# A change to a kernel

A Trainium2 kernel in Tile. Each change is traced through the code before it is run; then its result is given, and at the end why.

## The inputs

From the reference program:

~~~python
D_MODEL = 1024
BATCH = 1
SEQ = 512
DEPTH = 2
DEC_BATCH = 8
DEC_SEQ = 8
PAST_LEN = 2048
PAGE_SIZE = 128
RET_HEADS = 8
RET_DK = 64
RET_DV = 128
RET_CHUNK = 128
SWA_HEADS = 8
SWA_KV_HEADS = 2
SWA_GROUP = SWA_HEADS // SWA_KV_HEADS
SWA_HD = 64
WINDOW = 128
MEM_HEADS = 4
MEM_HD = 128
N_MEM = 256
D_FF = 4 * D_MODEL
ROPE_THETA = 10000.0
LN_EPS = 1e-5
GN_EPS = 1e-5
ALPHA = (2 * DEPTH) ** 0.25
BETA = (8 * DEPTH) ** -0.25
RET_QK_W = RET_HEADS * RET_DK
RET_V_W = RET_HEADS * RET_DV
SWA_Q_W = SWA_HEADS * SWA_HD
SWA_KV_W = SWA_KV_HEADS * SWA_HD
MEM_W = MEM_HEADS * MEM_HD
IN_WIDTHS = (RET_QK_W, RET_QK_W, RET_V_W, RET_V_W, SWA_Q_W, SWA_KV_W, SWA_KV_W, MEM_W, D_MODEL, D_MODEL, D_MODEL)
IN_IS_VALUE = (False, False, True, False, False, False, True, False, False, False, False)
IN_W = sum(IN_WIDTHS)
IN_OFFSETS = [int(o) for o in np.cumsum(IN_WIDTHS)[:-1]]
kernel_name = 'hybrid_retention_sinkswa_memxattn_step'
F32 = jnp.float32
~~~

The reference program's inputs, by name, type and shape:

~~~text
x_prompt: float32 [1, 512, 1024]
x_sample: float32 [8, 8, 1024]
state_ret: float32 [2, 8, 8, 64, 128]
cache_swa_k: float32 [2, 8, 128, 2, 64]
cache_swa_v: float32 [2, 8, 128, 2, 64]
cache_mem_k: float32 [2, 8, 256, 4, 128]
cache_mem_v: float32 [2, 8, 256, 4, 128]
mem_prompt: float32 [1, 256, 1024]
w_in: float32 [2, 1024, 7424]
w_br_ret: float32 [2, 1024, 1024]
w_br_swa: float32 [2, 512, 1024]
w_br_mem: float32 [2, 512, 1024]
w_out: float32 [2, 1024, 1024]
w_mem_kv: float32 [2, 1024, 1024]
attn_sinks: float32 [2, 8]
ret_gn_g: float32 [2, 8, 128]
ln1_g: float32 [2, 1024]
ln1_b: float32 [2, 1024]
w_up: float32 [2, 1024, 4096]
w_down: float32 [2, 4096, 1024]
ln2_g: float32 [2, 1024]
ln2_b: float32 [2, 1024]
~~~

## The kernel

This version passes the check below. Parts that the changes do not touch are left out, as marked.

~~~python
import numpy as np
import concourse.bass as bass
import concourse.bacc as bacc
import concourse.tile as tile
from concourse import mybir
from concourse.bass_utils import run_bass_kernel_spmd
F32 = mybir.dt.float32
F32R = mybir.dt.float32r
I32 = mybir.dt.int32
AF = mybir.ActivationFunctionType
ALU = mybir.AluOpType
AX = mybir.AxisListType
PSUM = bass.MemoryType.PSUM
DRAM = bass.MemoryType.DRAM
P = 128
D = 1024
SEQ = 512
DEPTH = 2
NB = 8
NT = 8
PAST = 2048
EPS = 1e-5
ALPHA = (2 * DEPTH) ** 0.25
NG = {"A": 256, "B": 320}
OFF = {"A": 0, "B": 256}
TOK = SEQ + NB * NT
UNITS = 154
SKEW_WO = 8
SKEW_UP = 8
LOOK = 24.0
EARLY = 0.6
EARLY_PE = -0.9
LEAD = 4.0
DN_SKEW = 7
START = 3
UPB = 2
STEP = 2
FAST = ((0, "A"), (0, "B"), (16, "A"), (16, "B"))
FAST_S = FAST
WARM = 8
XFROM = 5
XFLEX = True
XLANE = 2
N_A = 25
N_B = 15
SHUF = [(i + 16) % 32 for i in range(32)]
NEG = -1.0e30
COLS = dict(zip(
    ("rq", "rk", "rv", "rg", "sq", "sk", "sv", "mq", "gr", "gs", "gm"),
    (0, 512, 1024, 2048, 3072, 3584, 3712, 3840, 4352, 5376, 6400)))
def head_perm():
    n = np.arange(64)
    q, r = n // 32, n % 32
    return np.where(r < 16, q * 16 + r, 32 + q * 16 + (r - 16))
def gammas():
    return 1.0 - np.exp2(-5.0 - np.arange(8, dtype=np.float64))
def unit_order():
    o = [("mk", m) for m in range(4)] + [("mv", i) for i in range(4)]
    for p in range(4):
        o += [("rk", p), ("rq", p), ("rv", p, 0), ("rv", p, 1), ("rg", 2 * p), ("rg", 2 * p + 1)]
    o += [("sv", 0), ("sk", 0)] + [("sq", m) for m in range(4)]
    for m in range(8):
        o += [("gr", m), ("br", m)]
    o += [("mq", m) for m in range(4)]
    for g, b in (("gs", "bs"), ("gm", "bm")):
        for i in range(4):
# ... lines 67 to 71 left out
def pack_weights(w_in, w_br_ret, w_br_swa, w_br_mem, w_out, w_mem_kv, w_up, w_down):
# ... lines 73 to 77 left out
    def full(w, cols):
        return w[:, cols].reshape(8, P, P).transpose(1, 0, 2)
    def half(w, i):
        a = w[:, i * 256:(i + 1) * 256].reshape(4, P, 2, P)
        return a.transpose(1, 2, 0, 3).reshape(P, 8, P)
    for l in range(DEPTH):
        wb_swa = w_br_swa[l][swa_rows]
        for u, key in enumerate(order):
            k, m = key[0], key[1]
            if k in ("rq", "rk"):
# ... lines 88 to 92 left out
            elif k == "sk":
                v = full(w_in[l], COLS[k] + np.concatenate([perm, 64 + perm]))
            elif k in ("sv", "rg", "mq", "gr", "gs", "gm"):
                v = full(w_in[l], COLS[k] + m * P + np.arange(P))
            elif k == "rv":
# ... lines 98 to 100 left out
                v = a.transpose(1, 0, 2).reshape(P, 8, P)
            elif k == "mk":
                v = full(w_mem_kv[l], m * P + np.arange(P))
            elif k == "mv":
                a = w_mem_kv[l][m * 256:(m + 1) * 256, 512:].reshape(2, P, 512)
                v = a.transpose(1, 0, 2).reshape(P, 8, P)
# ... lines 107 to 120 left out
def make_consts():
# ... lines 122 to 125 left out
    pos = np.concatenate([np.arange(SEQ), np.tile(PAST + np.arange(NT), NB)]).astype(np.float32)
# ... lines 127 to 134 left out
    rope = np.stack([np.tile(cosT, (2, 1)), np.tile(sinT, (2, 1))], 1).astype(np.float32)
# ... lines 136 to 174 left out
    c["mm"] = np.tile(mm.reshape(1, 128).astype(np.float64), (P, 1))
    off, parts, o = {}, [], 0
# ... lines 177 to 181 left out
def mm_us(n):
    return n / 2400.0 + 0.0025
# ... lines 184 to 210 left out
def dn_skew(l):
    return 8 if l == DEPTH - 1 else DN_SKEW
class Clock:
    HOP = 0.15
    def __init__(self):
        self.te = dict.fromkeys(("tensor", "vector", "scalar", "gpsimd", "sync", "dma"), 0.0)
        self.mem = {}
    @property
    def now(self):
        return self.te["tensor"]
    @staticmethod
    def span(ap):
        step, rows = ap.ap[0]
        lo, p0 = ap.offset % step, ap.offset // step
        return lo, lo + sum((n - 1) * abs(st) for st, n in ap.ap[1:]) + 1, p0, p0 + rows
    def last(self, ap, kinds, eng=None):
        lo, hi, p0, p1 = self.span(ap)
        t = 0.0
        for l, h, q0, q1, kind, end, e in self.mem.get(ap.tensor.name, ()):
            if kind in kinds and l < hi and lo < h and q0 < p1 and p0 < q1:
                t = max(t, end if e == eng and (kind == "r" or eng == "tensor") else end + self.HOP)
        return t
    def note(self, ap, kind, end, eng):
        lo, hi, p0, p1 = self.span(ap)
        m = self.mem.setdefault(ap.tensor.name, [])
        if kind == "w":
            m[:] = [x for x in m if not (lo <= x[0] and x[1] <= hi and p0 <= x[2] and x[3] <= p1)]
        else:
            m[:] = [x for x in m if x[4] == "w" or x[6] != eng or x[:4] != (lo, hi, p0, p1)]
        m.append((lo, hi, p0, p1, kind, end, eng))
    def ready(self, aps):
        return max(self.last(a, "w") for a in aps)
    def free(self, name):
        return max((x[5] for x in self.mem.get(name, ())), default=0.0) + self.HOP
# ... lines 245 to 281 left out
    def __init__(self, eng, name, clock):
        self.eng, self.name, self.clock = eng, name, clock
    def __getattr__(self, fn):
        f = getattr(self.eng, fn)
        if fn == "preload_act_table_set":
            return f
        def timed(*a, **kw):
            r = f(*a, **kw)
            aps = [x for x in list(a) + [v for k, v in kw.items() if k != "accum_out"] if hasattr(x, "free_size")]
            local = [x for x in aps if x.space != DRAM]
            if local:
                self.clock.op(self.name, fn, local[0], local[1:], kw, aps[0].space == DRAM)
            return r
        return timed
class Engines:
    def __init__(self, nc, clock):
        for k in ("tensor", "vector", "scalar", "gpsimd", "sync"):
            setattr(self, k, Timed(getattr(nc, k), k, clock))
# ... lines 300 to 302 left out
    def __init__(self, clock):
        self.t = 0.0
        self.clock = clock
        self.gens = []
        self.tick = None
        self.late = []
    def add(self, gen, lane=0):
        self.gens.append([gen, self.clock.now, lane])
        self.gens.sort(key=lambda r: r[2])
    def later(self, fn, wait, *aps):
        self.late.append((self.t + wait, fn, aps))
    def flush(self, upto=None):
        due = [x for x in self.late if upto is None or x[0] <= upto or self.ok(x[2])]
        self.late = [x for x in self.late if x not in due]
        for _, f, _ in due:
            f()
    def ok(self, cond):
        if isinstance(cond, float):
            return cond <= self.clock.now
        return self.clock.ready(cond) - (EARLY_PE if isinstance(cond, Pe) else EARLY) <= self.clock.now
# ... lines 323 to 338 left out
    def step(self, rec):
        try:
            v = next(rec[0])
            rec[1] = self.clock.now + v if isinstance(v, float) else v
        except StopIteration:
            self.gens.remove(rec)
    def finish(self, gen):
        for rec in list(self.gens):
            while rec[0] is gen and rec in self.gens:
                self.step(rec)
    def drain(self):
        self.flush()
        while self.gens:
            busy = set()
            for rec in list(self.gens):
                if rec[2] in busy:
                    continue
                busy.add(rec[2])
                self.step(rec)
class Builder:
    def __init__(self, nc, tc, I, O, coff, pools):
        self.tc, self.I, self.O, self.coff = tc, I, O, coff
        self.clock = Clock()
        self.nc = Engines(nc, self.clock)
        self.sb, self.ps, self.dr = pools
        self.n = 0
        self.fill = Filler(self.clock)
# ... lines 366 to 373 left out
        self.fill.tick = self.tick
    def tile(self, shape, dt=F32, tag="A", bufs=None):
        self.n += 1
        bufs = bufs or {"A": N_A, "B": N_B}[tag]
        return self.sb.tile(shape, dt, tag=tag, name=f"{tag}{self.n}", bufs=bufs)
    def dram(self, shape):
        self.n += 1
        return self.dr.tile(shape, F32, tag=f"d{self.n}", name=f"d{self.n}", bufs=1)
    def bank(self, tag):
        self.n += 1
        t = self.ps.tile([P, 512], F32, tag=tag, name=f"p{tag}{self.n}", bufs={"g": 3, "a": 5}[tag])
        if tag == "g":
            self.banks.append(t.tensor.name)
            if len(self.banks) > 3:
                te = self.clock.te
                te["tensor"] = max(te["tensor"], self.clock.free(self.banks[-4]))
        return t
    def u(self, n=320):
        return self.tile([P, 320], tag="u", bufs=5)[:, :n]
    def tt(self):
        return self.tile([P, 320], tag="t", bufs=4)
    def small(self, n, tag):
        return self.tile([P, n], tag=tag, bufs=2)
    def warm(self):
        self.qz = self.tile([P, 2, 320], tag="qz", bufs=1)
        for e in range(2):
            self.nc.vector.memset(self.qz[:, e], 0.0)
        ps = self.bank("a")
        for _ in range(WARM):
            self.nc.tensor.matmul(ps[:, 0:128], lhsT=self.qz[:, 0, 0:128], rhs=self.qz[:, 0, 0:128], start=True,
                                  stop=True)
        t = self.small(2, "rr")
        self.nc.scalar.activation(t, self.qz[:, 0, 0:2], AF.Exp)
    def consts(self):
        self.ones = self.tile([P, P], F32R, tag="ones", bufs=1)
        t = self.u(P)
        self.nc.vector.memset(t, 1.0 / D)
        self.nc.scalar.copy(self.ones, t)
        w = self.I["cst"].shape[1]
        self.cst = self.tile([P, w], tag="cst", bufs=1)
        self.rope = self.tile([P, 2, TOK], tag="rope", bufs=1)
        self.par = self.tile([P, DEPTH, 52], tag="par", bufs=1)
    def c(self, name, rows=P):
        a, b = self.coff[name]
        return self.cst[:rows, a:b]
    def soonest(self, choices, *ins):
        c = self.clock
        t = max([c.now] + [c.ready((i,)) for i in ins])
        return getattr(self.nc, min(choices, key=lambda x: max(c.te[x[0]], t) + x[1])[0])
    def pick(self, *ins, bias=0.0):
        n = ins[0].free_size()
        return self.soonest((("vector", 0.068 + n / 960.0 + bias), ("gpsimd", 0.15 + n / 480.0)), *ins)
    def rounded(self, hi, src):
        n = src.free_size()
        e = self.soonest((("scalar", 0.094 + n / 1200.0), ("vector", 0.2 + n / 1920.0)), src)
        (e.copy if e is self.nc.scalar else e.tensor_copy)(hi, src)
    def split_into(self, hi, lo, src, flexible=False):
        if flexible:
            self.rounded(hi, src)
        else:
            self.nc.scalar.copy(hi, src)
        e = self.pick(hi) if flexible else self.nc.vector
        e.tensor_tensor(lo, src, hi.bitcast(F32), ALU.subtract)
    def fetch(self, u):
        self.raw[u] = self.tile([P, 8, P], tag="A")
        self.nc.sync.dma_start(self.raw[u], self.I["wall"][u])
        if u >= XFROM:
            next(self.between, lambda: None)()
    def split(self, u):
# ... lines 443 to 451 left out
        hi = self.tile([P, 8, P], F32R)
        lo = self.tile([P, 8, P], F32R, tag=tl)
        self.split_into(hi, lo, raw, True)
        self.w[u] = (hi, lo)
    def tick(self):
        n, u = len(self.use), self.split_next
        if u >= n or u - self.done > self.cap or self.use[u] > self.fill.t + LOOK:
            return
        c = self.clock
        urgent = self.use[u] < self.fill.t + LEAD
        if urgent or c.te["scalar"] < c.now + 0.3 and (u not in self.raw or c.ready((self.raw[u],)) < c.now):
            self.feed()
    def feed(self):
        while self.dma_next <= min(self.split_next + 2, len(self.use) - 1):
            self.fetch(self.dma_next)
            self.dma_next += 1
        self.split(self.split_next)
        self.split_next += 1
    def run(self, steps, cap=3):
        self.cap = cap
        last = {}
        for i, (units, *_) in enumerate(steps):
            for u in units:
                last[u] = i
        for i, (units, fn, tick) in enumerate(steps):
            while units and self.split_next <= max(units):
                self.feed()
            fn()
            for u in units:
                if last[u] == i:
                    self.done = max(self.done, u)
                    self.w.pop(u, None)
            if tick:
                self.fill.advance(tick)
    def gemm(self, ps, u, slots, xs):
        hi, lo = self.w[u]
        mm = self.nc.tensor.matmul
        n = len(slots)
        cols = ps.shape[1]
        for i, s in enumerate(slots):
            xh, xl = xs(i)
            mm(ps, lhsT=hi[:, s, :], rhs=xh, start=(i == 0), stop=False)
            mm(ps, lhsT=lo[:, s, :], rhs=xh, start=False, stop=False)
            mm(ps, lhsT=hi[:, s, :], rhs=xl, start=False, stop=(i == n - 1))
            if i % 2 and i < n - 1:
                self.fill.advance(6 * mm_us(cols))
    def mstep(self, u, g, X, evac, slots=range(8), base=0):
        n = NG[g]
        def fn():
            ps = self.bank("g")[:, :n]
            self.gemm(ps, u, list(slots), lambda i: (X[g]["h"][i // 4][:, i % 4, :], X[g]["l"][i // 4][:, i % 4, :]))
            evac(g, ps)
        return ([u], fn, 6 * mm_us(n))
    def both(self, u, X, evac, slots=range(8)):
        return [self.mstep(u, g, X, evac, slots) for g in "AB"]
    def pair_tiles(self, dt=F32):
        return {"A": self.tile([P, 4, 256], dt, tag="A"), "B": self.tile([P, 4, 320], dt, tag="B")}
    def feat_tiles(self, nt):
        r = {}
        for g in "AB":
            r[g] = {"h": [], "l": []}
            for k in "hl":
                for j in range(nt):
                    r[g][k].append(self.tile([P, 4, NG[g]], F32R, tag=g))
        return r
    def load_x(self, X):
        sync = self.nc.sync
        raws = []
        def part(g, j):
            raw = self.tile([P, 4, NG[g]], tag=g)
            sync.dma_start(raw, self.I["xT"][:, 4 * j:4 * j + 4, OFF[g]:OFF[g] + NG[g]])
            raws.append((g, raw))
        def const(*names):
            for k in names:
                sync.dma_start(getattr(self, k), self.I[k])
        todo = [lambda: part("A", 0), lambda: part("A", 1), lambda: const("cst"), lambda: part("B", 0),
                lambda: part("B", 1), lambda: const("rope", "par")]
        def split():
            for i in range(4):
                while i >= len(raws):
                    yield 0.5
                g, raw = raws[i]
                yield (raw,)
                X.setdefault(g, {"h": [], "l": []})
                h = self.tile([P, 4, NG[g]], F32R, tag=g)
                lo = self.tile([P, 4, NG[g]], F32R, tag=g)
                self.split_into(h, lo, raw, XFLEX)
                X[g]["h"].append(h)
                X[g]["l"].append(lo)
        self.between = iter(todo)
        return split()
    def load_mem(self, M):
        M["h"] = [self.tile([P, 4, 256], F32R) for _ in range(2)]
        M["l"] = [self.tile([P, 4, 256], F32R) for _ in range(2)]
        raws = [self.tile([P, 4, 256]) for _ in range(2)]
        for j in range(2):
            self.nc.scalar.dma_start(raws[j], self.I["memT"][:, 4 * j:4 * j + 4, :])
        for j in range(2):
            yield (raws[j],)
            self.split_into(M["h"][j], M["l"][j], raws[j])
    def start(self):
        M = self.M = {}
        mem = [self.tile([P, 4, 256]) for _ in range(2)]
        M["h"] = [self.tile([P, 4, 256], F32R) for _ in range(2)]
        M["l"] = [self.tile([P, 4, 256], F32R) for _ in range(2)]
        raw = [self.tile([P, 8, P]) for _ in range(START)]
        for u in range(START):
            self.w[u] = (self.tile([P, 8, P], F32R), self.tile([P, 8, P], F32R))
        parts = []
# ... lines 561 to 567 left out
        for h, o, r, src in parts:
            self.nc.sync.dma_start(r, src)
        for h, o, r, src in parts:
# ... lines 571 to 575 left out
    def first(self, evac):
        M = self.M
# ... lines 578 to 591 left out
    def rsqrt(self, out, v, n):
        V = self.nc.vector
        i = self.tile([P, n], I32, tag="gn", bufs=2)
        a = self.tile([P, n], F32, tag="gn", bufs=2)
        V.tensor_scalar(i, v.bitcast(I32), 1, None, ALU.logical_shift_right)
        V.tensor_scalar(out.bitcast(I32), i, -1.0, float(0x5F3759DF), ALU.mult, ALU.add)
        for _ in range(3):
            V.tensor_tensor(a, out, out, ALU.mult)
            V.scalar_tensor_tensor(a, a, -0.5, v, ALU.mult, ALU.mult)
            V.scalar_tensor_tensor(out, a, 1.5, out, ALU.add, ALU.mult)
    def norm_ev(self, g, y, l, gi, eps, out, scale=None, bias=1.0):
        nc = self.nc
        V, S, T, G = nc.vector, nc.scalar, nc.tensor, nc.gpsimd
# ... lines 605 to 607 left out
        def gb(q):
            return self.par[:, l, gi + q:gi + q + 1], self.par[:, l, gi + 8 + q:gi + 9 + q]
        def mean(ps, src, fast=True):
            if not fast or out is None and g == "A":
                yield Pe((src,))
                T.matmul(ps, lhsT=self.ones.bitcast(F32), rhs=src, start=True, stop=True)
                return
            yield (src,)
            hi, lo = (self.tt()[:, :n].bitcast(F32R) for _ in range(2))
            self.split_into(hi, lo, src, True)
            yield Pe((lo,))
            for i, x in enumerate((hi, lo)):
                T.matmul(ps, lhsT=self.ones, rhs=x, start=(i == 0), stop=(i == 1))
        def shift():
            pm = self.bank("a")[:, :n]
            yield from mean(pm, st["acc"], (gi, g) in FAST_S)
            yield (pm,)
            st["c"] = self.u(n)
            V.tensor_scalar(st["c"], pm, 4.0, None, ALU.mult)
            cb = st["c"].unsqueeze(1).to_broadcast([P, 4, n])
            self.pick(y[1], st["c"], bias=bias).tensor_tensor(y[1], y[1], cb, ALU.subtract)
        def half():
            c = st.pop("c")
            V.tensor_tensor(y[0], y[0], c.unsqueeze(1).to_broadcast([P, 4, n]), ALU.subtract)
            sq = self.tile([P, 4, n], tag=g)
            S.activation(sq, y[0], AF.Square)
            yield (sq,)
            V.scalar_tensor_tensor(st["acc"], c, -4.0, st["acc"], ALU.mult, ALU.add)
            self.pick(sq[:, 0:2], sq[:, 2:4], bias=bias).tensor_tensor(sq[:, 0:2], sq[:, 0:2], sq[:, 2:4], ALU.add)
            self.pick(sq[:, 0], sq[:, 1], bias=bias).tensor_tensor(sq[:, 0], sq[:, 0], sq[:, 1], ALU.add)
            self.pick(st["s2"], sq[:, 0], bias=bias).tensor_tensor(st["s2"], st["s2"], sq[:, 0], ALU.add)
        def last():
# ... lines 640 to 643 left out
            t = self.tile([P, 320], tag="ln", bufs=2)[:, :n]
# ... lines 645 to 652 left out
            r0 = self.tile([P, 320], tag="ln", bufs=2)[:, :n]
# ... lines 654 to 660 left out
            a = self.tile([P, 320], tag="ln", bufs=2)[:, :n]
# ... lines 662 to 666 left out
            def mult(i):
                j, k = pieces[i]
                if i == 2 and out is not None:
                    V.tensor_tensor(y[1], y[1], mb, ALU.subtract)
                e = G if i == 3 and out is None else V
                e.tensor_tensor(y[j][:, k], y[j][:, k], rb, ALU.mult)
                return y[j][:, k]
            def affine(q, dst, src, eng):
                gam, bet = gb(q)
                if eng is S:
                    S.activation(dst, src, AF.Identity, scale=gam, bias=bet)
                else:
                    V.tensor_scalar(dst, src, gam, bet, ALU.mult, ALU.add)
            def end(i):
                j, k = pieces[i]
                for q in (k.start, k.start + 1):
                    affine(4 * j + q, y[j][:, q], y[j][:, q], V)
                h = out[g]["h"][j][:, k]
                self.pick(y[j][:, k], h).tensor_tensor(out[g]["l"][j][:, k], y[j][:, k], h.bitcast(F32), ALU.subtract)
            if out is not None:
                out[g]["h"] += [self.tile([P, 4, n], F32R, tag=g) for _ in range(2)]
                out[g]["l"] += [self.tile([P, 4, n], F32R, tag=g) for _ in range(2)]
# ... lines 689 to 713 left out
        def ev(m, ps):
# ... lines 715 to 721 left out
            if m == 0:
                st["acc"] = self.tile([P, n], tag="acc" + g, bufs=1)
# ... lines 724 to 731 left out
            if m == 4:
                st["s2"] = self.tile([P, 512], tag={"A": "s", "B": "rc"}[g], bufs=1)[:, :n]
# ... lines 734 to 751 left out
    def rope_evac(self, ps, out, o, n):
        V = self.nc.vector
        sh = self.u(n)
        V.stream_shuffle(sh, ps, SHUF)
        V.tensor_tensor(out, ps, self.rope[:, 0, o:o + n], ALU.mult)
        V.tensor_tensor(sh, sh, self.rope[:, 1, o:o + n], ALU.mult)
        V.tensor_tensor(out, out, sh, ALU.add)
    def retention(self, l, p, qk, rv, sg, GR):
        nc = self.nc
        V, S, T = nc.vector, nc.scalar, nc.tensor
# ... lines 762 to 764 left out
        rc = self.tile([P, 512], tag="rc", bufs=1)
        nc.gpsimd.dma_start(rc, self.I["rc"][p])
        s0 = self.tile([P, 2, 512])
# ... lines 768 to 771 left out
        v2 = self.tile([P, 2, 256], F32R)
        self.split_into(v2[:64, 0], v2[:64, 1], rv[:64, 4, :])
        S.copy(v2[64:], v2[:64])
        vz = [self.tile([P, 2, 4, P], F32R) for _ in range(2)]
# ... lines 776 to 780 left out
        Pt = self.tile([P, 2, 4, P])
# ... lines 782 to 804 left out
        kq = self.tile([P, 2, 512])
# ... lines 806 to 809 left out
        ks = self.tile([64, 512])
# ... lines 811 to 814 left out
        kz = self.tile([P, 256], F32R)
# ... lines 816 to 836 left out
        s = self.tile([P, 4, P], tag="s", bufs=1)
# ... lines 838 to 854 left out
        ps = [self.bank("a"), self.bank("a")]
# ... lines 856 to 886 left out
        gn = self.tile([P, 2, 4, P])
        gs = self.tile([P, P], tag="u", bufs=5)
# ... lines 889 to 899 left out
        wt = self.tile([P, 2, 512])
        ws = self.tile([P, 2, 64], tag="ws", bufs=1)
# ... lines 902 to 904 left out
        ps = [self.bank("a"), self.bank("a")]
# ... lines 906 to 915 left out
        for src, g_, a, b in ((wt[:, :, 0:256], "A", 0, 256), (wt[:, :, 256:512], "B", 0, 256), (ws, "B", 256, 320)):
# ... lines 917 to 920 left out
    def softmax_swa(self, sb, ng, w, sink, mtag):
        nc = self.nc
        V, S = nc.vector, nc.scalar
# ... lines 924 to 948 left out
    def hi_lo(self, hi, lo, src):
        self.nc.scalar.copy(hi, src)
        yield (hi,)
        e = self.nc.vector if src.space == PSUM else self.pick(src, hi)
        e.tensor_tensor(lo, src, hi.bitcast(F32), ALU.subtract)
    def swa_prompt(self, l, c, sq, sk, sv, SW):
        nc = self.nc
        V, S, T = nc.vector, nc.scalar, nc.tensor
# ... lines 957 to 962 left out
        sb = [self.tile([P, 4, w]) for _ in range(2)]
        if c:
            qs = self.tile([P, 2, 4, P], F32R)
            kt = self.tile([P, 2, 2, 256], F32R)
# ... lines 967 to 971 left out
            for kv in range(2):
                r, o = slice(kv * 64, kv * 64 + 64), slice(64 - kv * 64, 128 - kv * 64)
                V.tensor_tensor(kt[r, kv, 1], sk[r, ks], kt[r, kv, 0].bitcast(F32), ALU.subtract)
                V.tensor_tensor(qs[o, kv], sq[g][r, :, a:a + P], qs[r, kv].bitcast(F32), ALU.subtract)
            yield (kt[64:, 1, 1],)
            for kv in range(2):
                r, o = slice(kv * 64, kv * 64 + 64), slice(64 - kv * 64, 128 - kv * 64)
                S.copy(kt[o, kv], kt[r, kv])
        for kv in range(2):
            r = slice(kv * 64, kv * 64 + 64)
            if c:
                yield Pe((qs[:, kv], kt[:, kv]))
            pss = [self.bank("a"), self.bank("a")]
            for h in range(4):
                o = pss[h // 2][:, h % 2 * w:(h % 2 + 1) * w]
                if c:
                    for j in range(2):
                        T.matmul(o, lhsT=qs[:, kv, h, :], rhs=kt[:, kv, j, :], start=(j == 0), stop=(j == 1))
                else:
                    T.matmul(o, lhsT=sq[g][r, h, a:a + P], rhs=sk[r, ks], start=True, stop=True)
            for ip in range(2):
                yield (pss[ip],)
                V.scalar_tensor_tensor(sb[kv][:, 2 * ip:2 * ip + 2, :],
                                       pss[ip][:, :2 * w].rearrange("p (i k) -> p i k", i=2),
                                       0.125, mask.unsqueeze(1).to_broadcast([P, 2, w]), ALU.mult, ALU.add)
        if c:
            del qs, kt
        del pss
        yield from self.softmax_swa(sb, 4, w, self.par[:, l, 40:48], "sw")
        pT = {}
        for kb in range(kb0, 2):
            pT[kb] = self.tile([P, 2, 512])
            pss = [self.bank("a"), self.bank("a")]
            for kv in range(2):
                o = (kb - kb0) * P
                for i in range(4):
                    T.transpose(pss[kv][:, i * P:(i + 1) * P], sb[kv][:, i, o:o + P], ident)
            yield (pss[0],)
            V.tensor_copy(pT[kb][:, 0, :], pss[0])
            yield (pss[1],)
            S.copy(pT[kb][:, 1, :], pss[1])
        del sb, pss
        yield Pe((pT[1],))
        ps = self.bank("a")
        for kb in range(kb0, 2):
            for kv in range(2):
                T.matmul(ps[kv * 64:kv * 64 + 64, :], lhsT=sv[:, c - 1 + kb, kv * 64:kv * 64 + 64],
                         rhs=pT[kb][:, kv, :], start=(kb == kb0), stop=(kb == 1))
        yield (ps,)
        yield from self.hi_lo(SW[g]["h"][0][:, :, a:a + P], SW[g]["l"][0][:, :, a:a + P],
                              ps.rearrange("p (i q) -> p i q", i=4))
    def swa_sample(self, l, sq, sk, sv, SW):
        nc = self.nc
        V, S, T = nc.vector, nc.scalar, nc.tensor
        ident = self.c("ident")
        kc = self.tile([P, 8, P])
        nc.gpsimd.dma_start(kc, self.I["swk"][l])
        vc = self.tile([P, 8, P])
        nc.gpsimd.dma_start(vc, self.I["swv"][l])
        sb = self.tile([P, 4, 160])
        qs = self.tile([P, 8, 32], tag="u", bufs=5)
        V.tensor_copy(qs.rearrange("p b (g t) -> p b g t", g=4),
                      sq["B"][:, :, 256:320].rearrange("p g (b t) -> p b g t", b=8))
        yield Pe((kc, qs))
        pss = [self.bank("a"), self.bank("a")]
        for kv in range(2):
            r = slice(kv * 64, kv * 64 + 64)
            for f in range(2):
                for b4 in range(4):
                    b = f * 4 + b4
                    qa = qs[r, b, :]
                    for rhs, o, n in ((kc[r, b, :], 0, P), (sk[r, 512 + f * 32:544 + f * 32], P, 32)):
                        T.matmul(pss[kv][b4 * 32:b4 * 32 + 32, f * 160 + o:f * 160 + o + n], lhsT=qa, rhs=rhs,
                                 start=True, stop=True, tile_position=(kv * 64, b4 * 32))
        for kv in range(2):
            yield (pss[kv],)
            V.scalar_tensor_tensor(sb[:, 2 * kv:2 * kv + 2, :], pss[kv][:, :320].rearrange("p (f k) -> p f k", f=2),
                                   0.125, self.c("sm").unsqueeze(1).to_broadcast([P, 2, 160]), ALU.mult, ALU.add)
        del pss
        yield from self.softmax_swa([sb], 4, 160, self.par[:, l, 48:52], "ss")
        pc = self.tile([P, 4, P])
        pn = self.tile([64, 2, P])
        ps = self.bank("a")
# ... lines 1055 to 1058 left out
        yield (ps, p2)
        S.copy(pc, ps.rearrange("p (j q) -> p j q", j=4))
        for kv in range(2):
            for f in range(2):
                V.tensor_copy(pn[f * 32:f * 32 + 32, kv, :], p2[:32, (2 * kv + f) * P:(2 * kv + f + 1) * P])
        del ps, p2
        yield Pe((pc, pn, vc))
        for f in range(2):
            po = self.bank("a")
            fr = slice(f * 32, f * 32 + 32)
            for kv in range(2):
                d = slice(kv * 64, kv * 64 + 64)
                T.matmul(po[d, 0:P], lhsT=sv[fr, 4, d], rhs=pn[fr, kv, :], start=True, stop=False,
                         tile_position=(f * 32, kv * 64))
                for b4 in range(4):
                    o = b4 * 32
                    T.matmul(po[d, o:o + 32], lhsT=vc[:, f * 4 + b4, d], rhs=pc[:, 2 * kv + f, o:o + 32],
                             start=False, stop=(b4 == 3))
            yield (po,)
            o = po[:, 0:P].rearrange("p (b g t) -> p g b t", b=4, g=4)
            cs = slice(256 + f * 32, 288 + f * 32)
            hi = SW["B"]["h"][0][:, :, cs].rearrange("p g (b t) -> p g b t", b=4)
            lo = SW["B"]["l"][0][:, :, cs].rearrange("p g (b t) -> p g b t", b=4)
            yield from self.hi_lo(hi, lo, o)
    def mem_prompt(self, h, mq, mk, mv, ME):
        nc = self.nc
        V, S, T = nc.vector, nc.scalar, nc.tensor
        ident = self.c("ident")
        sc = 128.0 ** -0.5
        p = self.tile([P, 4, 256])
        m = self.small(4, "mm")
        den = self.small(4, "md")
        yield Pe((mk,))
        pss = [self.bank("a"), self.bank("a")]
        for c in range(4):
            T.matmul(pss[c // 2][:, c % 2 * 256:(c % 2 + 1) * 256], lhsT=mq["AB"[c // 2]][:, h, c % 2 * P:(c % 2 + 1) * P],
                     rhs=mk[:, h, :], start=True, stop=True)
        for cp in range(2):
            yield (pss[cp],)
            V.tensor_reduce(m[:, 2 * cp:2 * cp + 2], pss[cp].rearrange("p (i k) -> p i k", i=2), AX.X, ALU.max)
        V.tensor_scalar(m, m, -sc, None, ALU.mult)
        yield (m,)
        for c in range(4):
            S.activation(p[:, c], pss[c // 2][:, c % 2 * 256:(c % 2 + 1) * 256], AF.Exp, bias=m[:, c:c + 1], scale=sc,
                         accum_out=den[:, c:c + 1])
            if c % 2:
                yield (den[:, c:c + 1],)
        del pss
        V.reciprocal(den, den)
        for c in range(4):
            V.tensor_scalar(p[:, c], p[:, c], den[:, c:c + 1], None, ALU.mult)
        yield Pe((p,))
        pT = self.tile([P, 2, 512])
        pss = [self.bank("a"), self.bank("a")]
        for kb in range(2):
            for c in range(4):
                T.transpose(pss[kb][:, c * P:(c + 1) * P], p[:, c, kb * P:(kb + 1) * P], ident)
        yield (pss[0],)
        V.tensor_copy(pT[:, 0, :], pss[0])
        yield (pss[1],)
        S.copy(pT[:, 1, :], pss[1])
        del pss, p
        yield Pe((pT, mv))
        ps = self.bank("a")
        for kb in range(2):
            T.matmul(ps, lhsT=mv[:, kb, h * P:(h + 1) * P], rhs=pT[:, kb, :], start=(kb == 0), stop=(kb == 1))
        yield (ps,)
        for i, g in enumerate("AB"):
            yield from self.hi_lo(ME[g]["h"][0][:, h, 0:256], ME[g]["l"][0][:, h, 0:256], ps[:, i * 256:(i + 1) * 256])
    def mem_load(self, name, l, b):
        t = self.tile([P, 4, 256] if name == "mck" else [P, 2, 512])
        self.nc.gpsimd.dma_start(t, self.I[name][l, b])
        return t
    def mem_ahead(self, kt, l, f):
        kt += [self.mem_load("mck", l, f * 4 + b) for b in range(2)]
        yield 0.0
    def mem_sample(self, kt, l, f, mq, ME):
        nc = self.nc
        V, S, T = nc.vector, nc.scalar, nc.tensor
        ident = self.c("ident")
        sc = 128.0 ** -0.5
        mm = self.c("mm").rearrange("p (b c) -> p b c", b=4)
        qz = self.tile([P, 4, 4, 32], tag="B")
        for b in range(4):
            V.tensor_tensor(qz[:, b], mq["B"][:, :, 256 + f * 32:288 + f * 32],
                            mm[:, b].unsqueeze(1).to_broadcast([P, 4, 32]), ALU.mult)
        ps = self.bank("a")
        for b in range(4):
            yield Pe((kt[b], qz))
            for h in range(4):
                T.matmul(ps[h * 32:h * 32 + 32, 0:256], lhsT=qz[:, b, h, :], rhs=kt[b][:, h, :],
                         start=(b == 0), stop=(b == 3), tile_position=(0, h * 32))
            if b < 2:
# ... lines 1152 to 1155 left out
        p = self.tile([P, 256], tag="u", bufs=5)
# ... lines 1157 to 1160 left out
        S.activation(p, ps[:, 0:256], AF.Exp, bias=m, scale=sc, accum_out=den)
        yield Pe((p,))
        V.reciprocal(den, den)
        ps = self.bank("a")
        for kb in range(2):
            T.transpose(ps[:, kb * P:(kb + 1) * P], p[:, kb * P:(kb + 1) * P], ident)
        pz = self.tile([P, 2, 4, P], tag="B")
        for kb in range(2):
            yield (ps[:, kb * P:(kb + 1) * P],)
            for b in range(4):
                V.tensor_tensor(pz[:, kb, b].rearrange("p (h c) -> p h c", h=4),
                                ps[:, kb * P:(kb + 1) * P].rearrange("p (h c) -> p h c", h=4),
                                mm[:, b].unsqueeze(1).to_broadcast([P, 4, 32]), ALU.mult)
        po = self.bank("a")
        for b in range(4):
            yield Pe((vt[b], pz))
            for kb in range(2):
                for h in range(4):
                    T.matmul(po[h * 32:h * 32 + 32, 0:P], lhsT=pz[:, kb, b, h * 32:h * 32 + 32],
                             rhs=vt[b][:, kb, h * P:(h + 1) * P], start=(b == 0 and kb == 0),
                             stop=(b == 3 and kb == 1), tile_position=(0, h * 32))
            if b < 2:
                vt.append(self.mem_load("mcv", l, f * 4 + b + 2))
        o = self.tile([P, P], tag="u", bufs=5)
        yield (po,)
        V.tensor_scalar(o, po[:, 0:P], den, None, ALU.mult)
        yield Pe((o,))
        ps = self.bank("a")
        T.transpose(ps[:, 0:P], o, ident)
# ... lines 1190 to 1193 left out
    def layer(self, l, X, pre):
        nc = self.nc
        V, S, T = nc.vector, nc.scalar, nc.tensor
        ident = self.c("ident")
        uid = {k: l * UNITS + i for i, k in enumerate(unit_order())}
        M = self.M
        mk = self.tile([P, 4, 256])
        mv = self.tile([P, 2, 512])
        mkd = self.dram([P, 4, 256])
        mvd = self.dram([P, 2, 512])
        if l == 0:
            self.xs = self.dram([P, 8, TOK])
        steps = []
        def mk_ev(m, ps):
            S.copy(mk[:, m, :], ps)
        def mk_step(m):
            def fn():
                ps = self.bank("g")[:, :256]
                self.gemm(ps, uid["mk", m], list(range(8)),
                          lambda i: (M["h"][i // 4][:, i % 4, :], M["l"][i // 4][:, i % 4, :]))
                mk_ev(m, ps)
            return ([uid["mk", m]], fn, 6 * mm_us(256))
        if l == 0:
            steps.append(self.first(mk_ev))
        steps += [mk_step(m) for m in range(0 if l else START, 4)]
        mvps = {}
        def mv_step(i):
            def fn():
                if i == 0:
                    mvps[0], mvps[1] = self.bank("g"), self.bank("g")
                hi, lo = self.w[uid["mv", i]]
                hi = hi.rearrange("p (k a) c -> p k (a c)", k=2)
                lo = lo.rearrange("p (k a) c -> p k (a c)", k=2)
# ... lines 1227 to 1236 left out
                if i == 3:
                    for t in range(2):
                        S.copy(mv[:, t, :], mvps[t])
                    nc.gpsimd.dma_start(self.O["mv"][l], mv)
                    nc.gpsimd.dma_start(mvd, mv)
                    nc.gpsimd.dma_start(mkd, mk)
            return ([uid["mv", i]], fn, 6 * mm_us(512))
        steps += [mv_step(i) for i in range(4)]
        def mk_out():
            for kb in range(2):
                yield Pe((mk, self.cst))
                ps = self.bank("a")
                for h in range(4):
                    T.transpose(ps[:, h * P:(h + 1) * P], mk[:, h, kb * P:(kb + 1) * P], ident)
                t = self.tile([P, 512], tag="B")
                yield (ps,)
                S.copy(t, ps)
                nc.gpsimd.dma_start(self.O["mk"][l, :, kb], t)
# ... lines 1255 to 1257 left out
        GR = {g: {"h": [], "l": []} for g in "AB"}
        xs = self.tile([P, 8, P], F32R)
        def stack():
            for j in range(2):
                for i, k in enumerate("hl"):
                    S.copy(xs[:, 4 * j:4 * j + 4, 64 * i:64 * i + 64], X["B"][k][j][:, :, 256:320])
        for p in range(4):
            if p % 2 == 0:
                for g in "AB":
                    for k in "hl":
                        GR[g][k].append(self.tile([P, 4, NG[g]], F32R, tag=g))
            qk = self.tile([P, 2, TOK], tag="B")
            rv = self.tile([P, 5, 256], tag="B")
            sg = self.tile([P, 2, TOK], tag="B")
            steps = []
            def rope_ev(idx, qk=qk):
                def ev(g, ps):
                    self.rope_evac(ps, qk[:, idx, OFF[g]:OFF[g] + NG[g]], OFF[g], NG[g])
                return ev
            steps += self.both(uid["rk", p], X, rope_ev(1)) + self.both(uid["rq", p], X, rope_ev(0))
            if p == 0 and l:
                s_ = steps
                steps = [s_[0], s_[2], s_[1], s_[3]]
            def rv_step(ts, p=p, rv=rv):
                us = [uid["rv", p, 0], uid["rv", p, 1]]
                def fn():
                    ps = self.bank("g")
                    for n, t in enumerate(ts):
                        g = "A" if t < 2 else "B"
                        a = t * P - OFF[g]
# ... lines 1288 to 1303 left out
                    if ts[0] < 4:
                        S.copy(rv[:, ts[0]:ts[-1] + 1, :], ps.rearrange("p (t c) -> p t c", c=256))
                    else:
                        t = self.u(256)
                        S.copy(t[:64], ps[64:, :256])
                        V.tensor_tensor(rv[:64, 4, :], ps[:64, :256], t[:64], ALU.add)
                return (us, fn, 0.0)
# ... lines 1311 to 1313 left out
            def rg_ev(e, sg=sg):
                def ev(g, ps):
                    t = self.tt()[:, :NG[g]]
                    S.activation(t, ps, AF.Tanh, scale=0.5)
                    V.scalar_tensor_tensor(sg[:, e, OFF[g]:OFF[g] + NG[g]], t, 1.0, ps, ALU.add, ALU.mult)
                return ev
# ... lines 1320 to 1322 left out
            self.fill.add(self.retention(l, p, qk, rv, sg, GR), 3)
        del xs
        steps = []
        skv = self.tile([P, TOK + 5 * P], tag="B")
# ... lines 1327 to 1329 left out
        def sv_ev(g, ps):
            n = NG[g]
            t = self.u(n)
            S.copy(t, ps)
            def gen():
                yield Pe((t,))
                pt = self.bank("a")
                for i in range(2):
# ... lines 1338 to 1349 left out
        def sk_ev(g, ps):
            o = OFF[g]
            self.rope_evac(ps, sk[:, o:o + NG[g]], o, NG[g])
            if g == "B":
                def gen():
                    yield Pe((sk[:, 384:576],))
                    pt = self.bank("a")
                    T.transpose(pt[:, 0:P], sk[:, 384:512], ident)
                    T.transpose(pt[:64, P:2 * P], sk[:, 512:576], ident)
                    t = self.u(256)
                    yield (pt[:, 0:P],)
                    V.tensor_copy(t[:, 0:P], pt[:, 0:P])
                    V.tensor_copy(t[:64, P:256], pt[:64, P:256])
                    nc.gpsimd.dma_start(self.O["swk_p"][l], t[:, 0:P])
                    nc.gpsimd.dma_start(self.O["swk_s"][l], t[:64, P:256])
                self.fill.add(gen(), 2)
        steps += self.both(uid["sv", 0], X, sv_ev) + self.both(uid["sk", 0], X, sk_ev)
        for m in range(4):
            def sq_ev(g, ps, m=m):
                self.rope_evac(ps, sq[g][:, m, :], OFF[g], NG[g])
            steps += self.both(uid["sq", m], X, sq_ev)
        self.run(steps)
        self.fill.drain()
        mg = [self.pair_tiles(), self.pair_tiles()]
        SW = self.feat_tiles(1)
        for c in range(4):
            self.fill.add(self.swa_prompt(l, c, sq, sk, sv, SW), 3)
        self.fill.add(self.swa_sample(l, sq, sk, sv, SW), 3)
        ts = {}
        def gate_ev(m):
            def ev(g, ps):
                t = self.tt()[:, :NG[g]]
                S.activation(t, ps, AF.Tanh, scale=0.5)
                ts[m, g] = t
            return ev
        def br_ev(m):
            def ev(g, ps):
                V.scalar_tensor_tensor(mg[m // 4][g][:, m % 4, :], ts.pop((m, g)), 1.0, ps, ALU.add, ALU.mult)
            return ev
        steps = []
        for m in range(8):
            steps += self.both(uid["gr", m], X, gate_ev(m)) + self.both(uid["br", m], GR, br_ev(m))
        self.run(steps, 3)
        del GR
        mk, mv = self.tile([P, 4, 256]), self.tile([P, 2, 512])
        nc.scalar.dma_start(mk, mkd)
        nc.scalar.dma_start(mv, mvd)
        mq = self.pair_tiles()
        steps = []
        for m in range(4):
            def mq_ev(g, ps, m=m):
                S.copy(mq[g][:, m, :], ps)
            steps += self.both(uid["mq", m], X, mq_ev)
        self.run(steps)
        self.fill.drain()
        ME = self.feat_tiles(1)
        mem = []
        for f in range(2):
            kt = []
            mem += [self.mem_prompt(2 * f, mq, mk, mv, ME), self.mem_ahead(kt, l, f),
                    self.mem_prompt(2 * f + 1, mq, mk, mv, ME), self.mem_sample(kt, l, f, mq, ME)]
        for gen in mem:
            self.fill.add(gen, 3)
        def add_ev(m, final=None):
            def ev(g, ps):
                w = self.u(NG[g])
                V.scalar_tensor_tensor(w, ts.pop((m, g)), 1.0, ps, ALU.add, ALU.mult)
                dst = mg[m // 4][g][:, m % 4, :]
                if final is None:
                    V.tensor_tensor(dst, dst, w, ALU.add)
                else:
                    V.tensor_tensor(w, dst, w, ALU.add)
                    h = final[g]["h"][m // 4][:, m % 4, :]
                    S.copy(h, w)
                    lo = final[g]["l"][m // 4][:, m % 4, :]
                    self.fill.later(lambda: V.tensor_tensor(lo, w, h.bitcast(F32), ALU.subtract), 1.5, h)
            return ev
        steps = []
# ... lines 1428 to 1432 left out
        self.run(steps)
        del SW
        M2 = self.feat_tiles(2)
        y = {}
        def load_y():
            src = self.I["xT"] if l == 0 else self.xs
            for g in "AB":
                y[g] = [self.tile([P, 4, NG[g]], tag=g) for _ in range(2)]
                for j in range(2):
                    nc.scalar.dma_start(y[g][j], src[:, 4 * j:4 * j + 4, OFF[g]:OFF[g] + NG[g]])
# ... lines 1443 to 1452 left out
        self.run(steps)
        del ME
        def skewed(keys, src, ev, skew, order="AB"):
            n = len(keys) - skew
            r = []
            for m in range(n):
                r += self.both(uid[keys[m]], src, ev(m))
            for g in order:
                r += [self.mstep(uid[keys[m]], g, src, ev(m)) for m in range(n, len(keys))]
            return r
        S.preload_act_table_set("natural_log_exp_and_others")
        X1 = {g: {"h": [], "l": []} for g in "AB"}
        n1 = {g: self.norm_ev(g, y[g], l, 0, 4 * EPS, X1, 2 * ALPHA) for g in "AB"}
        def wo_ev(m):
            def ev(g, ps):
                if (m, g) == (7, "B"):
                    self.fill.finish(n1["A"].st["last"])
                n1[g](m, ps)
            return ev
        self.run(skewed([("wo", m) for m in range(8)], M2, wo_ev, SKEW_WO), SKEW_WO + 1)
        del M2
        X2 = None if l == DEPTH - 1 else {g: {"h": [], "l": []} for g in "AB"}
        for c in range(4):
            H = self.feat_tiles(2)
            def up_ev(m, H=H):
                def ev(g, ps):
                    r = self.u(NG[g])
                    S.activation(r, ps, AF.Relu)
                    h = H[g]["h"][m // 4][:, m % 4, :]
                    S.activation(r, r, AF.Square)
                    self.rounded(h, r)
                    lo = H[g]["l"][m // 4][:, m % 4, :]
                    self.fill.later(lambda: self.pick(r, h).tensor_tensor(lo, r, h.bitcast(F32), ALU.subtract),
                                    4.0 if m < 6 else 1.5, h)
                return ev
            steps = []
            if c == 0:
                for g in "AB":
                    steps += [self.lazy(uid["up", c, m], g, X1, up_ev(m), n1) for m in range(SKEW_UP)]
                for m in range(SKEW_UP, 8):
                    steps += [self.lazy(uid["up", c, m], g, X1, up_ev(m), n1) for g in "AB"]
                self.run(steps, SKEW_UP)
                self.fill.drain()
# ... lines 1496 to 1502 left out
            def ev(m, c=c):
                def e(g, ps):
                    yt = y[g][m // 4][:, m % 4, :]
                    if c == 0:
                        V.scalar_tensor_tensor(yt, yt, ALPHA, ps, ALU.mult, ALU.add)
                    else:
                        V.tensor_tensor(yt, yt, ps, ALU.add)
                return e
# ... lines 1511 to 1524 left out
    def lazy(self, u, g, X, evac, norm):
        n = NG[g]
        def fn():
            self.fill.finish(norm[g].st["last"])
            self.mstep(u, g, X, evac)[1]()
        return ([u], fn, 6 * mm_us(n))
def kernel(**inputs):
# ... lines 1532 to 1569 left out
    I = {k: nc.dram_tensor("in_" + k, v.shape, F32, kind="ExternalInput").ap() for k, v in ar.items()}
    O = {k: nc.dram_tensor("out_" + k, s, F32, kind="ExternalOutput").ap() for k, s in outs.items()}
    with tile.TileContext(nc) as tc:
        with tc.tile_pool(name="sb", bufs=1) as sb, tc.tile_pool(name="ps", bufs=1, space=PSUM) as ps, \
                tc.tile_pool(name="dr", bufs=1, space=bass.MemoryType.DRAM) as dr:
            with tc.manual_schedule():
                B = Builder(nc, tc, I, O, coff, (sb, ps, dr))
# ... lines 1577 to 1579 left out
                X = {}
                B.fill.add(B.load_x(X), XLANE)
                B.start()
                for l in range(DEPTH):
                    X = B.layer(l, X, [])
# ... lines 1585 to 1593 left out
    mk = o["mk"].transpose(0, 2, 1, 3).reshape(DEPTH, 1, 256, 4, P)
    mv = o["mv"].transpose(0, 2, 1, 3).reshape(DEPTH, 1, 256, 4, P)
# ... lines 1596 to 1603 left out
~~~

## The check

Each version is built for the chip and then run in the instruction-level simulator with its race detector on. The run must end, and the outputs must be finite and agree with the reference within bounds. A version can fail by a data race, a semaphore race, a deadlock, NaN or inf, wrong values, a read of memory that it has not written, or a refusal by the build. The simulator fills memory that was never written with NaN and refuses most reads of bytes that still belong to an earlier tile. Tile gives a tile its slot at its first write; tiles of one tag take their slots in the order in which the code first writes them, while other ready work may be reordered; a deadlock over slots is found when the kernel is built. The race detector takes semaphore waits and drains, with what follows from them, as order. Queue order serves between TensorE's matmuls and transposes, except in the row-tile case below; on another engine it does not order a compute instruction's write after an earlier compute instruction's read, whatever the distance. It also counts as data races, when nothing orders them, two engines on one PSUM bank and 32-partition quadrant, reads included; two matmuls from different row tiles of one tiling mode into one bank and quadrant; and two Pool instructions in which different Q7 cores both read or both write the same 16 partitions, the cores being counted from each operand's start partition. A wait on an engine's compute instruction covers its earlier compute instructions. Most reads of SBUF or PSUM bytes last written under another tensor's name are refused, padding included.

## Change 1, to the kernel above

~~~diff
--- before.py
+++ after.py
@@ -1085,14 +1085,22 @@
         V, S, T = nc.vector, nc.scalar, nc.tensor
         ident = self.c("ident")
         sc = 128.0 ** -0.5
-        p = self.tile([P, 4, 256])
         m = self.small(4, "mm")
         den = self.small(4, "md")
-        yield Pe((mk,))
+        q = self.tile([P, 2, 512], F32R)
+        for i, g in enumerate("AB"):
+            src, hi = mq[g][:, h, 0:256], q[:, 0, i * 256:(i + 1) * 256]
+            self.rounded(hi, src)
+            yield (hi,)
+            self.pick(src, hi).tensor_tensor(q[:, 1, i * 256:(i + 1) * 256], src, hi.bitcast(F32), ALU.subtract)
+        yield Pe((q, mk[1]))
         pss = [self.bank("a"), self.bank("a")]
         for c in range(4):
-            T.matmul(pss[c // 2][:, c % 2 * 256:(c % 2 + 1) * 256], lhsT=mq["AB"[c // 2]][:, h, c % 2 * P:(c % 2 + 1) * P],
-                     rhs=mk[:, h, :], start=True, stop=True)
+            for i, (a, b) in enumerate(((0, 0), (0, 1), (1, 0))):
+                T.matmul(pss[c // 2][:, c % 2 * 256:(c % 2 + 1) * 256], lhsT=q[:, a, c * P:(c + 1) * P],
+                         rhs=mk[b][:, h, :], start=(i == 0), stop=(i == 2))
+        del q
+        p = self.tile([P, 4, 256])
         for cp in range(2):
             yield (pss[cp],)
             V.tensor_reduce(m[:, 2 * cp:2 * cp + 2], pss[cp].rearrange("p (i k) -> p i k", i=2), AX.X, ALU.max)
@@ -1108,20 +1116,24 @@
         for c in range(4):
             V.tensor_scalar(p[:, c], p[:, c], den[:, c:c + 1], None, ALU.mult)
         yield Pe((p,))
-        pT = self.tile([P, 2, 512])
         pss = [self.bank("a"), self.bank("a")]
         for kb in range(2):
             for c in range(4):
                 T.transpose(pss[kb][:, c * P:(c + 1) * P], p[:, c, kb * P:(kb + 1) * P], ident)
-        yield (pss[0],)
-        V.tensor_copy(pT[:, 0, :], pss[0])
-        yield (pss[1],)
-        S.copy(pT[:, 1, :], pss[1])
-        del pss, p
-        yield Pe((pT, mv))
+        del p
+        pT = [self.tile([P, 2, 512], F32R) for _ in range(2)]
+        for kb in range(2):
+            yield (pss[kb],)
+            self.rounded(pT[0][:, kb], pss[kb])
+            yield (pT[0][:, kb],)
+            V.tensor_tensor(pT[1][:, kb], pss[kb], pT[0][:, kb].bitcast(F32), ALU.subtract)
+        del pss
+        yield Pe((pT[1], mv[1]))
         ps = self.bank("a")
         for kb in range(2):
-            T.matmul(ps, lhsT=mv[:, kb, h * P:(h + 1) * P], rhs=pT[:, kb, :], start=(kb == 0), stop=(kb == 1))
+            for i, (a, b) in enumerate(((0, 0), (0, 1), (1, 0))):
+                T.matmul(ps, lhsT=mv[b][:, kb, h * P:(h + 1) * P], rhs=pT[a][:, kb, :], start=(kb == 0 and i == 0),
+                         stop=(kb == 1 and i == 2))
         yield (ps,)
         for i, g in enumerate("AB"):
             yield from self.hi_lo(ME[g]["h"][0][:, h, 0:256], ME[g]["l"][0][:, h, 0:256], ps[:, i * 256:(i + 1) * 256])
@@ -1391,9 +1403,17 @@
             steps += self.both(uid["gr", m], X, gate_ev(m)) + self.both(uid["br", m], GR, br_ev(m))
         self.run(steps, 3)
         del GR
-        mk, mv = self.tile([P, 4, 256]), self.tile([P, 2, 512])
-        nc.scalar.dma_start(mk, mkd)
-        nc.scalar.dma_start(mv, mvd)
+        mk, mv = [], []
+        def mem_parts():
+            for parts, src in ((mk, mkd), (mv, mvd)):
+                t = self.tile(src.shape)
+                nc.scalar.dma_start(t, src)
+                parts += [self.tile(src.shape, F32R, tag="B") for _ in range(2)]
+                yield (t,)
+                self.rounded(parts[0], t)
+                yield (parts[0],)
+                self.pick(t, parts[0]).tensor_tensor(parts[1], t, parts[0].bitcast(F32), ALU.subtract)
+        self.fill.add(mem_parts(), 2)
         mq = self.pair_tiles()
         steps = []
         for m in range(4):
~~~

### Trace

1. Hunks in the order of the diff.
- `mem_prompt`, first part: the `p` allocation (tag A) moves later. New tile `q` [P,2,512] F32R (tag A) holds the rounded and residual halves of `mq`. The score matmul becomes three products, with `mk` now a list of two. `del q` follows.
- `mem_prompt`, second part: `pT` becomes two F32R tiles (tag A), filled by `rounded` and a V subtract from the PSUM banks `pss`. The value matmul becomes three products per `kb`, with `mv` a list.
- `layer`: two A tiles with direct DMA loads are replaced by a generator `mem_parts` in lane 2. It takes a transient A tile `t` and two F32R tiles of tag B each for `mk` and `mv`, so four B tiles in all.

2. Who fills `mk` and `mv` before `mk[1]` is indexed? `mem_parts` is added before the mq steps. The line `self.fill.drain()` after `self.run(steps)` runs every generator to its end. The `mem_prompt` generators are created only after that, and their bodies run later still. They receive the same list objects that `parts +=` extends in place. Both lists have length 2 by then, so no index error occurs.

3. Is `q` completely written before it is read? For i=0, g="A", columns 0..255 of plane 0 come from `mq["A"][:, h, 0:256]` and plane 1 gets the difference. For i=1, columns 256..511 come from `mq["B"][:, h, 0:256]`. The matmul for c=0 reads `q[:, a, 0:128]`, for c=2 columns 256..383, and for c=3 columns 384..511. The old code used "A" for c=0,1 and "B" for c=2,3, so the mapping agrees.

4. Do the matmul flags hold? In one bank, c=0 runs i=0,1,2 with start on the first, then c=1 starts a new group on columns 256..511. The start of c=1 clears the bits of the bank, but c=0 has finished its three products by then. By the Trainium skill's PSUM page only bits are cleared, not data, so the sum for c=0 stays. The value matmul has start at kb=0,i=0 and stop at kb=1,i=2: six products, one group. Products (hi,hi), (hi,lo), (lo,hi) give the expected accuracy. This closes on the values.

5. Are the operands legal for their engines? `rounded` may choose scalar or vector; both read PSUM. The residual of `pT` uses V with one PSUM input (`pss[kb]`) and one SBUF input. `self.pick` may choose gpsimd, but in the new lines its inputs are `mq`, `q`, `t` and `parts`, all SBUF. Both matmul operands are F32R. Each reader follows its writer through tracked tiles. No fault found here.

6. Tag A. The two long-lived A tiles for `mk` and `mv` go; `t` is transient. One prompt holds `q`, then `p`, then two `pT`. Before it held `p` and `pT`. The local `hi` still names a slice of `q` after `del q`, which at worst keeps one more. The peak is at most about two above the old prompt, and two standing tiles have gone, so A does not grow noticeably.

7. Tag B has `N_B = 15` slots. A [P,4,256] F32R tile is 4096 bytes against the 5120 bytes of [P,4,320], so the slot size does not change and the number is what counts. During the gr/br steps and the mq steps:
- `X["B"]`: h and l, two each, 4, still needed by the gs and gm gates.
- `mg`: 2. `SW["B"]`: 2, one h and one l.
- `skv`: 1. `sq["B"]`: 1 if `sq` comes from `pair_tiles` (its allocation is left out, its indexing `sq["B"]` fits).
- `GR["B"]`: 4 up to `del GR`.
After `del GR` that leaves 10. The four new tiles make 14, and `mq["B"]` makes 15. Does this stage fit? Exactly, provided no weight `lo` tile sits in B (the choice of `tl` in `split` is left out).

8. Next stage, after the drain. Taking `skv` and `sq` as released after their last use, the live B tiles are X 4, mg 2, SW 2, mq 1, the four parts, so 13. `ME = self.feat_tiles(1)` adds 2 when the first `mem_prompt` reaches `hi_lo`: 15. All 15 slots are now occupied. If release follows the Python name instead, `skv` and `sq` would still be counted and the total would already be 17.

9. What is written next in B? The lane 3 order is prompt 0, ahead, prompt 1, sample 0, prompt 2, ahead, prompt 3, sample 1. `mem_sample` opens with `qz = self.tile([P, 4, 4, 32], tag="B")` and writes it on V at once; later comes `pz = self.tile([P, 2, 4, P], tag="B")`. These are the 16th tile and, if `qz` is not yet gone, the 17th. In the old code the same moment had 11 + 2 = 13, which fits in 15.

10. Can any of the 15 be released before `qz` is written?
- The four parts: `mk` and `mv` are read by prompts 2 and 3, which follow sample 0 in the same lane.
- `mq["B"]`: read by `mem_sample` itself and by both later prompts.
- `ME["B"]`: awaits prompts 1..3, both samples, and then the bm units.
- `X["B"]`: read by gs and gm gate steps. `mg`: read and written through `add_ev`.
- `SW["B"]`: only this pair can go early, after the last bs matmul of group B.

11. Is `qz` written before that last bs matmul? The run between creation of the generators and `del SW` carries the gs and bs units (lines 1428 to 1432 are left out). Two prompts precede sample 0, each a handful of matmuls and evacuations. Eight m, two groups, gate plus branch, at 24 and about 12 matmuls of 0.11 to 0.14 us, make roughly 70 us of PE work that the filler interleaves with. Sample 0 should therefore be reached well inside that run, when SW is still needed. `advance` is left out, so this pacing is likely rather than proven.

12. What happens then? The V write to `qz` waits for a slot. Under `tc.manual_schedule()` V issues its instructions in the order written, and the remaining `add_ev` evacuations stand behind it on V. The bs matmuls that would free SW need PSUM banks of tag "g", which those evacuations empty. The parts are freed only by prompts 2 and 3, issued after sample 0. So the wait has no way out, and the builder looks for slot cycles at build.

13. Remaining places. The DRAM tile `mkd` is written by a gpsimd DMA in `mv_step` and read by the scalar DMA in `mem_parts`, in the same roles as before; Tile tracks it. M2 and y, 4 and 2 B tiles later, add pressure if `mk` and `mv` outlive the prompts.

14. Weighing. Dataflow, groups, dtypes and engine choices close. The four B tiles that live through all the memory prompts bring B to 15 before `qz` and `pz` ask for a slot, with the earliest release behind them in issue order. A slot deadlock found at build is the forecast. The doubt is the left-out pacing and allocations: if sample 0 came after the bs units, the count would just fit.

Verdict before the run: it deadlocks (chance of passing: 35 in 100).

### Result

The version deadlocked.

~~~text
DeadlockException: Deadlock detected!
Tile B716_5187 (needed by I-5188, InstTensorTensor from kernel.py::289) is waiting for a slot of tag 'B' of pool 'sb' (bufs=15); all of that tag's slots are held by B440_3103, B442_3105, B445_3108, B446_3109, B626_4516, B629_4526, B630_4527, B633_4564, B634_4565, B63_361, B64_362, B652_4757, B653_4758, B65_376, B66_377.
If the tiles on a line above must be live at the same time, raise bufs= for their tag or give some of them another tag.
  line 1592, in kernel: with tile.TileContext(nc) as tc:
~~~

## Trying a fix

Steps 8, 9 and 12 found it: B716_5187 is `qz`; the fifteen holders are X 4, `mg` 2, `SW` 2, `mq` 1, `ME` 2 and the standing parts B629, B630, B633 and B634. Each prompt reads only its head, so a transient split suffices.

~~~diff
--- before.py
+++ after.py
@@ -1088,4 +1088,9 @@
         m = self.small(4, "mm")
         den = self.small(4, "md")
+        w = self.tile([P, 4, 256], F32R, tag="B")
+        yield (mk, mv)
+        self.split_into(w[:, 0], w[:, 1], mk[:, h, :], True)
+        wv = [w[:, 2 + j].rearrange("p (k c) -> p k c", k=2) for j in range(2)]
+        self.split_into(wv[0], wv[1], mv[:, :, h * P:(h + 1) * P], True)
         q = self.tile([P, 2, 512], F32R)
         for i, g in enumerate("AB"):
@@ -1094,11 +1099,11 @@
             yield (hi,)
             self.pick(src, hi).tensor_tensor(q[:, 1, i * 256:(i + 1) * 256], src, hi.bitcast(F32), ALU.subtract)
-        yield Pe((q, mk[1]))
+        yield Pe((q, w))
         pss = [self.bank("a"), self.bank("a")]
         for c in range(4):
             for i, (a, b) in enumerate(((0, 0), (0, 1), (1, 0))):
                 T.matmul(pss[c // 2][:, c % 2 * 256:(c % 2 + 1) * 256], lhsT=q[:, a, c * P:(c + 1) * P],
-                         rhs=mk[b][:, h, :], start=(i == 0), stop=(i == 2))
-        del q
+                         rhs=w[:, b, :], start=(i == 0), stop=(i == 2))
+        del q, hi
         p = self.tile([P, 4, 256])
         for cp in range(2):
@@ -1129,9 +1134,9 @@
             V.tensor_tensor(pT[1][:, kb], pss[kb], pT[0][:, kb].bitcast(F32), ALU.subtract)
         del pss
-        yield Pe((pT[1], mv[1]))
+        yield Pe((pT[1], w))
         ps = self.bank("a")
         for kb in range(2):
             for i, (a, b) in enumerate(((0, 0), (0, 1), (1, 0))):
-                T.matmul(ps, lhsT=mv[b][:, kb, h * P:(h + 1) * P], rhs=pT[a][:, kb, :], start=(kb == 0 and i == 0),
+                T.matmul(ps, lhsT=w[:, 2 + b, kb * P:(kb + 1) * P], rhs=pT[a][:, kb, :], start=(kb == 0 and i == 0),
                          stop=(kb == 1 and i == 2))
         yield (ps,)
@@ -1404,15 +1409,7 @@
         self.run(steps, 3)
         del GR
-        mk, mv = [], []
-        def mem_parts():
-            for parts, src in ((mk, mkd), (mv, mvd)):
-                t = self.tile(src.shape)
-                nc.scalar.dma_start(t, src)
-                parts += [self.tile(src.shape, F32R, tag="B") for _ in range(2)]
-                yield (t,)
-                self.rounded(parts[0], t)
-                yield (parts[0],)
-                self.pick(t, parts[0]).tensor_tensor(parts[1], t, parts[0].bitcast(F32), ALU.subtract)
-        self.fill.add(mem_parts(), 2)
+        mk, mv = self.tile([P, 4, 256]), self.tile([P, 2, 512])
+        nc.scalar.dma_start(mk, mkd)
+        nc.scalar.dma_start(mv, mvd)
         mq = self.pair_tiles()
         steps = []
~~~

With 11 standing B tiles a prompt reaches 12 with `w`, and a sample 13 with `qz` and `pz`, as in the passing kernel. `w` takes 4096 of 5120 bytes. Tag A again keeps `mk` and `mv`, with `q`, then `p`, then two `pT` tiles as transients. The six-product arithmetic stays. The remaining doubt is tag A beside the weights and `kt`, and the shifted pacing of left-out steps; passing is the likelier outcome. Chance of passing: 76 in 100.

The patched version passed the check.

The pass confirms that the build finds slots once no split part of `mk` or `mv` outlives its prompt; the run was in the simulator, not on a chip. The patch cures the slot cycle and keeps all three-product matmuls. It gives up splitting ahead in lane 2: each prompt now splits its head first. The forecast's counts of 12 and 13 B tiles and its view of tag A were not measured, and `del q, hi` was not tested alone.

## Why change 1 failed

The rule, from the check and the message, is that a tile waits for a slot while every slot of its tag is held, and that a wait which only work behind it can end is a deadlock. Before the change `mk` and `mv` stood in tag A, so tag B held 11 tiles when `qz` was first written, with room for `qz` and `pz`.

On a chip. The build stops while the instructions are being ordered, so no program exists and nothing reaches a chip.

The trace in hindsight. Steps 7 to 10 decided it, and they hold: 4 + 2 + 2 + 1 + 4 + 2 gives 15, and the holder list fits that count group by group. Step 8 left open whether `skv` and `sq` would make 17; the fifteen holders leave no room for them. Step 7's proviso about a weight `lo` tile in B concerns the earlier mq stage, so the list does not settle it; it shows only that no such tile seems to hold a B slot at the deadlock. Step 11 rested on the left-out `advance` and bs lines. Its guess that sample 0 comes while `SW` is needed is borne out by B445 and B446 among the holders. Step 12's chain through the vector queue and the PSUM banks fits, though the message prints only the wait and its holders. Step 13's doubt about M2 and `y` was not reached in the failing build; the patched version, whose prompts leave no split part of `mk` or `mv` standing in B, was built past that stage.

To carry over. When a change gives long-lived tiles a shared tag, count that tag's live tiles at every first write of the tag while they live. Where the count passes the slots, ask whether some holder's last use can end without work that stands behind that write.
